# A change to a kernel

A Trainium2 kernel in Tile. Each change is traced through the code before it is run; then its result is given, and at the end why.

## The inputs

From the reference program:

~~~python
D_MODEL = 2048
BATCH = 1
SEQ = 256
DEPTH = 2
N_MIXERS = 3
ROPE_THETA = 500000.0
ROPE_FRACTION = 4
Q_BLOCK = 128
NORM_EPS = 1e-6
ADA_CHUNKS = 6
FFN_HIDDEN = -(-8 * D_MODEL // (3 * 256)) * 256
DA_HEADS = D_MODEL // 128
DA_QK_DIM = 64
DA_V_DIM = 2 * DA_QK_DIM
DA_Q_COLS = DA_HEADS * 2 * DA_QK_DIM
DA_IN = 2 * DA_Q_COLS + DA_HEADS * DA_V_DIM
SSD_INNER = 2 * D_MODEL
SSD_HEAD_DIM = 64
SSD_HEADS = SSD_INNER // SSD_HEAD_DIM
SSD_GROUPS = 8
SSD_HPG = SSD_HEADS // SSD_GROUPS
SSD_STATE = 128
SSD_CONV = 4
SSD_CHUNK = 128
SSD_CONV_DIM = SSD_INNER + 2 * SSD_GROUPS * SSD_STATE
SSD_IN = SSD_INNER + SSD_CONV_DIM + SSD_HEADS
SA_HEADS = D_MODEL // 128
SA_KV_HEADS = 4
SA_HEAD_DIM = 128
SA_REP = SA_HEADS // SA_KV_HEADS
IDX_HEADS = 16
IDX_DIM = 64
TOPK_MAX = 256
SA_IN = SA_HEADS * SA_HEAD_DIM + 2 * SA_KV_HEADS * SA_HEAD_DIM + IDX_HEADS * IDX_DIM + IDX_DIM + IDX_HEADS
kernel_name = 'hybrid_diffattn_ssd_dsa_block'
~~~

The reference program's inputs, by name, type and shape:

~~~text
x: float32 [1, 256, 2048]
c: float32 [1, 2048]
positions: int32 [1, 256]
norm1_g: float32 [2, 2048]
norm2_g: float32 [2, 2048]
ada_w: float32 [2, 2048, 12288]
ada_b: float32 [2, 12288]
ffn_w_gate_up: float32 [2, 2048, 11264]
ffn_w_down: float32 [2, 5632, 2048]
da_w_in: float32 [1, 2048, 6144]
da_w_out: float32 [1, 2048, 2048]
da_q_norm_g: float32 [1, 64]
da_k_norm_g: float32 [1, 64]
da_lambda_q1: float32 [1, 64]
da_lambda_k1: float32 [1, 64]
da_lambda_q2: float32 [1, 64]
da_lambda_k2: float32 [1, 64]
da_subln_g: float32 [1, 128]
ssd_w_in: float32 [1, 2048, 10304]
ssd_conv_w: float32 [1, 4, 6144]
ssd_conv_b: float32 [1, 6144]
ssd_dt_bias: float32 [1, 64]
ssd_a_log: float32 [1, 64]
ssd_d_skip: float32 [1, 64]
ssd_norm_g: float32 [1, 4096]
ssd_w_out: float32 [1, 4096, 2048]
sa_w_in: float32 [0, 2048, 4176]
sa_w_out: float32 [0, 2048, 2048]
sa_q_norm_g: float32 [0, 128]
sa_k_norm_g: float32 [0, 128]
sa_idx_k_norm_g: float32 [0, 64]
~~~

## The kernel

This version passes the check below. Parts that the changes do not touch are left out, as marked.

~~~python
import math
from collections import deque
from contextlib import ExitStack
import concourse.bass as bass
import concourse.tile as tile
from concourse import mybir
from concourse.bass_isa import ReduceOp
from concourse.masks import make_identity
from concourse._compat import with_exitstack
F32 = mybir.dt.float32
F32R = mybir.dt.float32r
BF16 = mybir.dt.bfloat16
I32 = mybir.dt.int32
U16 = mybir.dt.uint16
AF = mybir.ActivationFunctionType
ALU = mybir.AluOpType
AX = mybir.AxisListType
PSUM = bass.MemoryType.PSUM
D = 2048
T = 256
F = 5632
EPS = 1e-6
NEG = -1.0e30
INV_FREQ = [1.0, 0.1939227432012558, 0.03760603070259094, 0.007292664609849453,
            0.0014142135623842478, 0.00027424818836152554, 5.3182957344688475e-05,
            1.0313385246263351e-05]
LAMBDA_INIT = 0.8 - 0.6 * math.exp(-0.3 * 0)
RAW_BUFS = 7
W_BUFS = 4
RIPE = 1
LOADS_AHEAD = 6
PACE = 4
N_EARLY = 6
EPI = 3
TURNED = 7
A_BUFS = 9
BLOCK_PAIRS = (1, 4)
ADA_UNITS = 140
METER = 10000.0
DA_RATE = 0.9
FFN_RATES = ((0.7, 0.66), (1.0, 0.5))
SSD_CHUNKS = [(512 * i, 512) for i in range(17)] + [(8704, 384), (9088, 384), (9472, 384), (9856, 448)]
def chunks_of(n, width=512):
    return [(i, width) for i in range(0, n, width)]
def unit_blocks(w, rows, chunks):
    import numpy as np
    k = w.shape[0]
    parts = []
    for col, n in chunks:
        b = w[:, col:col + n].reshape(k // rows, rows // 128, 128, n)
        parts.append(np.ascontiguousarray(b.transpose(0, 2, 1, 3)).reshape(-1))
    return np.concatenate(parts)
class Units:
    def __init__(self, flat, k, rows, chunks, offset=0):
        self.flat, self.k, self.rows = flat, k, rows
        self.at = {}
        for col, n in chunks:
            self.at[col] = (offset, n)
            offset += k * n
        self.end = offset
    def unit(self, row, col, n):
        o, width = self.at[col]
        assert n == width and row % self.rows == 0
        a = self.rows // 128
        return bass.AP(tensor=self.flat.tensor, offset=self.flat.offset + o + row * n,
                       ap=[[a * n, 128], [n, a], [1, n]])
def two_pi_parts():
    r = 2.0 * math.pi
    c1 = math.floor(r * 512.0) / 512.0
    r -= c1
    c2 = math.floor(r * 2.0 ** 21) / 2.0 ** 21
    r -= c2
    c3 = math.floor(r * 2.0 ** 33) / 2.0 ** 33
    return c1, c2, c3, r - c3
@with_exitstack
def block_kernel(ctx: ExitStack, tc: tile.TileContext, x, x_t, columns_in, ssd_columns, da_columns, c, ada_w,
                 ffn_gu, ffn_dn, da_in, da_out,
                 ssd_in, dt_bias, a_log, d_skip, ssd_out, out, upto="all"):
    nc = tc.nc
    ada_head = Units(ada_w, D, 512, chunks_of(512, 256))
    ada_first = Units(ada_w, D, 256, [(512 * i, 512) for i in range(1, 8)], ada_head.end)
    ada_rows, o = {}, ada_first.end
    for l in range(2):
        for v in range(2 - 2 * l, 6):
            ada_rows[l, v] = Units(ada_w, D, 128, chunks_of(D, 1024), o)
            o = ada_rows[l, v].end
    ffn_gu = [Units(ffn_gu, D, 256, chunks_of(2 * F), l * 2 * D * F) for l in range(2)]
    ffn_dn = [Units(ffn_dn, F, 256, chunks_of(D), l * D * F) for l in range(2)]
    da_in, da_out = Units(da_in, D, 256, chunks_of(3 * D)), Units(da_out, D, 256, chunks_of(D))
    ssd_in, ssd_out = Units(ssd_in, D, 256, SSD_CHUNKS), Units(ssd_out, 2 * D, 256, chunks_of(D))
    pe, act, dve, pool, sp = nc.tensor, nc.scalar, nc.vector, nc.gpsimd, nc.sync
    load = {"pe": 0.0, "dve": 0.0, "dma": 0.0}
    class Metered:
        def __init__(self, engine, key, cost):
            self.engine, self.key, self.cost = engine, key, cost
        def __getattr__(self, name):
            fn = getattr(self.engine, name)
            def issue(dst, *a, **k):
                load[self.key] += self.cost(dst, a, k)
                return fn(dst, *a, **k)
            return issue
    def columns(ap):
        n = 1
        for d in ap.shape[1:]:
            n *= d
        return n
    pe = Metered(pe, "pe", lambda d, a, k: columns(d) * (0.42 if a and a[0].dtype == F32R else 0.84) + 3)
    dve = Metered(dve, "dve", lambda d, a, k: columns(d) * 1.04 + 65)
    const = ctx.enter_context(tc.tile_pool(name="const", bufs=1))
    rawp = ctx.enter_context(tc.tile_pool(name="rawp", bufs=RAW_BUFS))
    wp = ctx.enter_context(tc.tile_pool(name="wp", bufs=W_BUFS))
    actp = ctx.enter_context(tc.tile_pool(name="actp", bufs=4))
    rowp = ctx.enter_context(tc.tile_pool(name="rowp", bufs=1))
    t2 = ctx.enter_context(tc.tile_pool(name="t2", bufs=4))
    sm = ctx.enter_context(tc.tile_pool(name="sm", bufs=16))
    psum = ctx.enter_context(tc.tile_pool(name="psum", bufs=4, space=PSUM))
    ctx.enter_context(tc.manual_schedule())
    def bank(tag):
        return psum.tile([128, 512], F32, tag=tag, name=tag, bufs={"mm": 4, "wk": 3, "po": 1}[tag])
    def tmp(name="tmp"):
        return t2.tile([128, 512], F32, tag="t2", name=name)
    def small(n, name="sm"):
        return sm.tile([128, 8], F32, tag="sm", name=name)[:, :n]
    def bcast(ap1, n):
        return bass.AP(tensor=ap1.tensor, offset=ap1.offset, ap=[[0, 128], [1, n]])
    fifo = deque()
    lagging = []
    waiting = {"u": 0, "a": 0}
    limit = {"u": W_BUFS, "a": 4}
    jobs = deque()
    ripe = deque()
    ada = {"rate": 0.0, "acc": 0.0}
    free = {"wk": 3, "po": 1, "epi": EPI, "e0": 3, "e1": 1, "on": 1}
    def take(what, n=1):
        while free[what] < n:
            yield
        free[what] -= n
    def give(what, n=1):
        free[what] += n
    active = []
    apart = []
    pending = deque()
    gap = {"n": 0}
    hurry = []
    def step_all():
        for gs in (active, apart):
            for g in list(gs):
                if next(g, StopIteration) is StopIteration:
                    gs.remove(g)
        gap["n"] -= 1
        if pending and gap["n"] <= 0 and pending[0][0]():
            _, g, n = pending.popleft()
            gap["n"] = n
            if next(g, StopIteration) is not StopIteration:
                active.append(g)
    def room():
        if not ada.get("metered"):
            return True
        if max(load["dve"] + 1200.0 * len(ripe), load["dma"]) > load["pe"] + ada["metered"]:
            return False
        return True
    def tick():
# ... lines 163 to 167 left out
        for k in ("dve", "dma"):
            load[k] = max(load[k], load["pe"] - 4000.0)
        while ada["acc"] >= 1.0 and len(jobs) > ada.get("floor", 0) and room():
            jobs.popleft()()
            ada["acc"] -= 1.0
# ... lines 173 to 175 left out
    def flush_jobs(left=0):
        while len(jobs) > left:
            jobs.popleft()()
            while ripe:
                ripe.popleft()[1]()
        while ripe:
            ripe.popleft()[1]()
    def flush_steps():
        while active or pending:
            step_all()
    def step_until(gen):
        while gen in active:
            step_all()
    def pop():
        kind, fn = fifo.popleft()
        if kind == "c":
            fn()
            return
        if waiting["u"] <= 1:
            low_parts()
        done = fn()
        waiting[kind] -= 1 if done is None else done
        if kind == "u":
            tick()
    def flush():
        low_parts()
        while fifo:
            pop()
    def call(fn):
        fifo.append(("c", fn))
    def split_unit(w, row, col, n, p=wp, at=slice(0, 2)):
        raw = rawp.tile([128, 2, 512], F32, tag="raw", name="raw")
        load["dma"] += 730.0 * (at.stop - at.start)
        sp.dma_start(raw[:, at, :n], w.unit(row, col, n)[:, at, :])
        wh = p.tile([128, 2, 512], F32R, tag="wh", name="wh", bufs=W_BUFS)
        wl = p.tile([128, 2, 512], F32R, tag="wl", name="wl", bufs=W_BUFS)
        act.copy(wh[:, at, :n], raw[:, at, :n])
        low_parts()
        lagging.append(lambda: dve.tensor_tensor(wl[:, at, :n], raw[:, at, :n], wh[:, at, :n].bitcast(F32),
                                                 op=ALU.subtract))
        return wh, wl
    def low_parts():
        while lagging:
            lagging.pop(0)()
    def push_unit(w, row, col, n, mm, at=slice(0, 2)):
        while waiting["u"] >= limit["u"]:
            pop()
        u = split_unit(w, row, col, n, at=at)
        waiting["u"] += 1
        fifo.append(("u", lambda: mm(u)))
    def push_raw(w, row, col, fn, ring, n=512):
        while waiting["a"] >= limit["a"]:
            pop()
        raw = ring.tile([128, 1024 // n, n], F32, tag="araw", name="araw", bufs=A_BUFS)
        load["dma"] += 1460.0
        sp.dma_start(raw, w.unit(row, col, n))
        waiting["a"] += 1
        fifo.append(("a", lambda: fn(raw)))
    def products(ps, hl, half, w, n, first, last, tiles=(0, 1)):
        h, l = hl
        wh, wl = w
        for a in tiles:
            k = 2 * half + a
            pe.matmul(ps[:, :n], h[:, k, :], wh[:, a, :n], start=first and a == tiles[0], stop=False)
            pe.matmul(ps[:, :n], h[:, k, :], wl[:, a, :n], start=False, stop=False)
            pe.matmul(ps[:, :n], l[:, k, :], wh[:, a, :n], start=False, stop=last and a == tiles[-1])
    def feature_products(bk, hl, half, w, n, first, last):
        h, l = hl
        wh, wl = w
        for a in range(2):
            k = 2 * half + a
            for v, m in ((wh, h), (wh, l), (wl, h)):
                for f in range(n // 128):
                    o = (f % 2) * 256
                    pe.matmul(bk()[f // 2][:, o:o + 256], v[:, a, f * 128:(f + 1) * 128],
                              m[:, k, :], start=first and a == 0 and v is wh and m is h and f % 2 == 0,
                              stop=last and a == 1 and v is wl, skip_group_check=True)
    class Block:
        def __init__(self, w, row, c1, c2, ring):
            self.g, self.u = (self.load(w, row, c) for c in (c1, c2))
            self.ring = ring
        def load(self, w, row, col):
            raw = rawp.tile([128, 2, 512], F32, tag="raw", name="raw")
            load["dma"] += 1460.0
            sp.dma_start(raw, w.unit(row, col, 512))
            return raw
        def sums(self, n):
            t = self.ring.tile([128, 2, 512], F32, tag="sums", name="sums")
            g, u = self.g, self.u
            if n == 0:
                self.a = t
                dve.tensor_tensor(t[:, 0, :], g[:, 0, :], u[:, 0, :], op=ALU.add)
                dve.tensor_tensor(t[:, 1, :], u[:, 0, :], u[:, 1, :], op=ALU.add)
            else:
                self.b = t
                dve.tensor_tensor(t[:, 0, :], self.a[:, 0, :], u[:, 1, :], op=ALU.add)
                dve.tensor_tensor(t[:, 1, :], t[:, 0, :], g[:, 1, :], op=ALU.add)
        def push(self, fns):
            for raw, at, fn in zip((self.g, self.u, self.a, self.b), (0, 1, 0, 0), fns):
# ... lines 275 to 277 left out
                wh = wp.tile([128, 2, 512], F32R, tag="wh", name="wh", bufs=W_BUFS)
                wl = wp.tile([128, 2, 512], F32R, tag="wl", name="wl", bufs=W_BUFS)
# ... lines 280 to 286 left out
        def __init__(self, tags=("mm", "mm")):
            self.tags = tags
            self.b = None
        def __call__(self):
            if self.b is None:
                self.b = [bank(t) for t in self.tags]
            return self.b
    tail = []
    def push_features(bk, hq, w, row, col, n, first, last):
        def run(u, half):
            feature_products(bk, hq(), half, u, n, first and half == 0, last and half == 1)
        for half in range(2):
            push_unit(w, row + half * 256, col, n, lambda u, half=half: run(u, half))
    def push_k4(bk, hq, w, row, col, n, first, last, keep=False, between=None):
        def run(u, half):
            def block(b):
                products(bk()[b], hq()[b], half, u, n, first and half == 0, last and half == 1)
            if keep:
                tail.append(block)
                return 0
            for b in range(2):
                block(b)
                if hurry and b == 0:
                    step_all()
            return 1
# ... lines 312 to 317 left out
    def act_tiles():
        return (actp.tile([128, 4, 256], F32R, tag="ah", name="ah"),
                actp.tile([128, 4, 256], F32R, tag="al", name="al"))
    def blocks(hl):
        return [tuple(t[:, :, b * 128:(b + 1) * 128] for t in hl) for b in range(2)]
    def split_act(parts):
        h, l = act_tiles()
        for at, src in parts:
            act.copy(at(h), src)
            dve.tensor_tensor(at(l), src, at(h).bitcast(F32), op=ALU.subtract)
        return blocks((h, l))
    def halfwords(src, p):
        h = p.tile([128, 2, 512], U16, tag="halfwords", name="halfwords", bufs=4)
        act.copy(h, src.bitcast(U16).rearrange("p (f e) -> p e f", e=2))
        return h
    def turn(h, p):
        t = p.tile([128, 8, 128], U16, tag="turned", name="turned", bufs=4)
        sp.dma_start_transpose(t, h.rearrange("p e f -> p (e f)"))
        return t
    def words(dst, t):
        act.copy(dst.bitcast(U16).rearrange("p k (t e) -> p k t e", e=2),
                 t.rearrange("p (e k) t -> p k t e", e=2))
    ident = const.tile([128, 128], F32, name="ident")
    make_identity(nc, ident)
    cols = const.tile([128, 209], F32, name="cols")
# ... lines 343 to 345 left out
    cT = const.tile([128, 16], F32, name="cT")
    act.activation(cT, cols[:, 0:16], AF.Silu)
    xt = [const.tile([128, D], F32, name=f"x_{b}") for b in range(2)]
    xq = [[xt[b][:, q * 512:(q + 1) * 512] for q in range(4)] for b in range(2)]
    ones = const.tile([128, 1], F32, name="ones")
    dve.memset(ones, 1.0)
    neghalf = const.tile([128, 16], F32, name="neghalf")
# ... lines 353 to 356 left out
    subc = const.tile([128, 1], F32, name="subc")
    def rstd_of(ss, n, count, name, v=None):
        v = small(n, name) if v is None else v
        pool.tensor_scalar(v, ss, 1.0 / count, EPS, op0=ALU.mult, op1=ALU.add)
        pool.tensor_tensor(v, v, neghalf[:, :n], op=ALU.pow)
        return v
    sums4 = const.tile([128, 16], F32, name="sums4")
    ssq = [[sums4[:, 8 * l + 4 * b:8 * l + 4 * b + 4] for b in range(2)] for l in range(2)]
    def square_sum(src, dst):
        j = tmp("junk")
        act.activation(j, src, AF.Square, accum_out=dst)
    mods = {}
    c_rows = [rowp.tile([128, 1024], F32, tag=f"crow{i}", name=f"crow{i}") for i in range(2)]
# ... lines 370 to 374 left out
    def keep_warm(n):
        for _ in range(n):
            pe.matmul(idle[:, 0:128], ident, ident, start=True, stop=True)
    keep_warm(8)
    def copy_c_rows():
        for i, ps in enumerate(turned_c):
            act.copy(c_rows[i // 2][:, (i % 2) * 512:(i % 2 + 1) * 512], ps)
    part1 = const.tile([128, 8], F32, name="part1")
    def dot_job(layer, vec, finish, halves=(0, 1)):
        st = {}
        def unit(hf, j, i):
            def run():
                if not (i or j):
                    st[hf] = finish(hf)
                raw = rawp.tile([128, 2, 512], F32, tag="raw", name="raw")
# ... lines 390 to 392 left out
                def use():
                    t, done = st[hf]
                    dst = (part1 if i else t)[:, j:j + 1]
                    dve.scalar_tensor_tensor(rv, rv, 1.0, c_rows[i], op0=ALU.mult, op1=ALU.mult, accum_out=dst)
                    if i and j == 7:
                        dve.tensor_tensor(t, t, part1, op=ALU.add)
                        done()
# ... lines 400 to 406 left out
    def fin_column(nm, key, bias, g=None):
        whole = mods[nm, key] = const.tile([128, 16], F32, name=f"{nm}{key}")
        def begin(hf):
            sl = slice(8 * hf, 8 * hf + 8)
            t = whole[:, sl]
            def done():
                dve.tensor_tensor(t, t, bias[:, sl], op=ALU.add)
                if g is not None:
                    dve.scalar_tensor_tensor(t, t, 1.0, g[:, sl], op0=ALU.add, op1=ALU.mult)
                known.add((nm, key, hf))
            return t, done
        return begin
    gate_cols = const.tile([128, 32], F32, name="gate_cols")
    pool.memset(gate_cols, 0.0)
    gate_dram = tc.dram_tile([2, 8, 128], F32, name="gate_row")
    def fin_gate(key):
        n = ("m0", "f0", "m1", "f1").index(key)
        def begin(hf):
            t = gate_cols[:, 8 * hf:8 * hf + 8]
            def steps():
# ... lines 427 to 439 left out
                if ("G", key) not in mods:
                    mods["G", key] = rowp.tile([128, D], F32, tag="gate", name="gate")
# ... lines 442 to 446 left out
    def start(gen):
        if next(gen, StopIteration) is not StopIteration:
            active.append(gen)
        return gen
    class Norm:
        def __init__(self, par, S, Tm):
            self.par, self.S, self.Tm = par, S, Tm
            self.ps, self.r = {}, {}
            self.h, self.whole = {}, {}
        def rstd(self, b):
            s = small(1, "ssum")
            dve.tensor_reduce(s, ssq[self.par][b], axis=AX.X, op=ALU.add)
            self.r[b] = rstd_of(s, 1, D, "rstd")
        def scaled(self, b, q, on_dve=False):
            xn = tmp("xn")
            if on_dve:
                dve.tensor_scalar(xn, xq[b][q], self.r[b], None, op0=ALU.mult)
            else:
                act.mul(xn, xq[b][q], self.r[b])
            return xn
        def transposes(self, b, q, xn, tag="wk"):
            ps = bank(tag)
            for i in range(4):
                pe.transpose(ps[:, i * 128:(i + 1) * 128], xn[:, i * 128:(i + 1) * 128], ident)
            self.ps[b, q] = ps
# ... lines 472 to 491 left out
            def low():
                for a in range(2):
                    k2 = slice(2 * a, 2 * a + 2)
                    dve.tensor_tensor(l[:, k2, :], hm3[:, k2, :], h[:, k2, :].bitcast(F32), op=ALU.subtract)
# ... lines 496 to 498 left out
        def push_q(self, q, w, col, n, bk, features=False, between=None, qs=range(4)):
            if features:
                push_features(bk, lambda: self.whole[q], w, q * 512, col, n, q == qs[0], q == qs[-1])
            else:
                push_k4(bk, lambda: self.h[q], w, q * 512, col, n, q == qs[0], q == qs[-1], between=between)
        def push(self, w, col, n, bk, features=False, after=None, qs=range(4)):
            for q in qs:
                self.push_q(q, w, col, n, bk, features, qs=qs)
                if after and q == 1:
                    call(after)
    def ahead_unit(end, i):
        w, col, n = end["next"]
        end.setdefault("xs", []).append(split_unit(w, i * 256, col, n, end["xp"]))
    def cross(end, norm, w, col, n, bk, leave):
        resid, xs = end["resid"], end["xs"]
        def first(b, q, halves=(0, 1)):
            for i in halves:
                products(bk()[b], norm.h[q][b], i, xs[2 * q + i], n, q == 0 and i == 0, False)
# ... lines 517 to 526 left out
        tail[-1](1)
        waiting["u"] -= len(tail)
        tail.clear()
        norm.finish(0, 0)
# ... lines 531 to 536 left out
        def scale():
            xn[0] = norm.scaled(1, 0, True)
            xn[1] = norm.scaled(1, 1)
# ... lines 540 to 566 left out
    def cross_half(end, norm, w, col, n, bk, leave, ncol, nbk, collect):
        resid, xs = end["resid"], end["xs"]
        def first(b, q, halves=(0, 1)):
            for i in halves:
                products(bk()[b], norm.h[q][b], i, xs[2 * q + i], n, q == 0 and i == 0, q == 1 and i == 1)
# ... lines 572 to 581 left out
        tail[-1](1)
        waiting["u"] -= len(tail)
        tail.clear()
        norm.finish(0, 0)
# ... lines 586 to 590 left out
        def scale():
            xn[0] = norm.scaled(1, 0, True)
            xn[1] = norm.scaled(1, 1)
# ... lines 594 to 609 left out
    def late_norm(norm, key):
        while not all((v, key, 1) in known for v in "ST"):
# ... lines 612 to 615 left out
        for i, (b, q) in enumerate(parts):
# ... lines 617 to 622 left out
            give("wk")
    def residual(ps, b, ch, gate, par, final=False):
        t = tmp("res")
        dve.tensor_tensor(t, ps, gate[:, ch * 512:(ch + 1) * 512], op=ALU.mult)
        dve.tensor_tensor(xq[b][ch], xq[b][ch], t, op=ALU.add)
        if final:
            q = sp if ch == 3 else pool
            q.dma_start(out[0, b * 128:(b + 1) * 128, ch * 512:(ch + 1) * 512], xq[b][ch])
        else:
            square_sum(xq[b][ch], ssq[par][b][:, ch:ch + 1])
    def residuals(bk, ch, key, par, final=False, blocks=(0, 1)):
        while ("G", key, ch // 2) not in known:
            step_all()
        for b in blocks:
            residual(bk()[b], b, ch, mods["G", key], par, final)
    ph = ExitStack()
    dc = ph.enter_context(tc.tile_pool(name="dc", bufs=1))
    op_ = ph.enter_context(tc.tile_pool(name="op", bufs=8))
    pha, phs = ExitStack(), ExitStack()
    first = phs.enter_context(tc.tile_pool(name="first", bufs=1))
    held = {}
    def open_dp():
        phs.close()
        held["dp"] = pha.enter_context(tc.tile_pool(name="dp", bufs=1))
    cT32 = first.tile([128, 512], F32, name="cT32").rearrange("p (k m) -> p k m", m=32)
    dve.tensor_copy(cT32, cT[:, :, None].to_broadcast([128, 16, 32]))
    da_cols = dc.tile([128, 36], F32, name="da_cols")
# ... lines 650 to 652 left out
    lv = first.tile([128, 4, 64], F32, name="lv")
    def small_loads():
        sp.dma_start(da_cols, da_columns[:, 0:36])
        sp.dma_start(lv, da_columns[:, 36:292].rearrange("p (i d) -> p i d", i=4))
    ls = dc.tile([128, 2], F32, name="ls")
    def rotary_tables():
        posf = dc.tile([128, 18], F32, name="posf")[:, 0:2]
        dve.tensor_copy(posf, posi)
        ang = dc.tile([128, 2, 8], F32, name="ang")
# ... lines 662 to 669 left out
        for name, off in (("sin", 0.0), ("cos", 0.25)):
            t = dc.tile([128, 2, 8], F32, name=name)
            kk = dc.tile([128, 2, 8], F32, name=name + "k")
            kh = dc.tile([128, 2, 8], F32, name=name + "h")
# ... lines 674 to 699 left out
        for nm, sc in (("q", 0.125), ("k", 1.0)):
            gb, gc = gbs[nm], gcol[nm]
            A = dc.tile([128, 2, 16], F32, name=f"A{nm}")
            Bt = dc.tile([128, 2, 16], F32, name=f"B{nm}")
# ... lines 704 to 717 left out
    nlam = dc.tile([128, 1], F32, name="nlam")
    negm = dc.tile([128, 128], BF16, name="negm")
# ... lines 720 to 722 left out
    identb = dc.tile([128, 128], BF16, name="identb")
    S0 = const.tile([128, 16], F32, name="S0")
    T0 = const.tile([128, 16], F32, name="T0")
    norm_a = Norm(0, S0, T0)
    granules = [(0,), (1,)] + [(2 * g, 2 * g + 1) for g in range(1, 8)]
    last_granule = len(granules) - 1
    def push_mods(g, item):
        st = {}
        nk = len(granules[g])
        sl = slice(granules[g][0], granules[g][0] + nk)
        def products_of(tiles):
            for k, w in tiles:
                t = k % 4
                pe.matmul(st["ps"][32 * t:32 * t + 32, :256 * nk], cT32[:, k, :], w, start=(k < 4), stop=(k >= 12),
                          tile_position=(0, 32 * t), skip_group_check=True)
# ... lines 738 to 752 left out
        def finish():
            ps2 = bank("wk")
            for i in range(2 * nk):
                pe.transpose(ps2[:, i * 128:(i + 1) * 128], st["sb"][:, i * 128:(i + 1) * 128], ident)
            if g == 0:
                keep_warm(5)
            ts = small(2 * nk, "ada")
            dve.tensor_reduce(ts, ps2[:, :256 * nk].rearrange("p (i t m) -> p i t m", i=2 * nk, t=4)[:, :, :, 0],
                              axis=AX.X, op=ALU.add)
            dve.tensor_tensor(T0[:, sl], ts[:, 0:nk], b_cols[0, 0][:, sl], op=ALU.add)
            dve.tensor_tensor(S0[:, sl], ts[:, nk:2 * nk], b_cols[0, 1][:, sl], op=ALU.add)
            dve.scalar_tensor_tensor(S0[:, sl], S0[:, sl], 1.0, n1c[0][:, sl], op0=ALU.add, op1=ALU.mult)
# ... lines 765 to 771 left out
    def x_feature(k):
        return xt[k // 8][:, (k % 8) * 256:(k % 8 + 1) * 256]
    def x_quarter(q):
        return xt[q // 2][:, (q % 2) * 1024:(q % 2 + 1) * 1024]
    def token_sums():
        acc = held["sums"] = tmp("xsum")
        for q in range(4):
            sq = [op_.tile([128, 4, 128], F32, tag=("oh", "ol")[a], name=f"xsq{a}").rearrange("p a n -> p (a n)")
                  for a in range(2)]
            for a in range(2):
                act.activation(sq[a], x_quarter(q)[:, a * 512:(a + 1) * 512], AF.Square)
                if q or a:
                    dve.tensor_tensor(acc, acc if q else sq[0], sq[a], op=ALU.add)
    def token_rstd():
        ps = bank("wk")
        for b in range(2):
            for a in range(2):
                o = a * 256 + b * 128
                pe.matmul(ps[:, b:b + 1], held["sums"][:, o:o + 128], ones, start=a == 0, stop=a == 1)
        ss, r = small(2, "ss0"), small(2, "r0")
        dve.tensor_scalar(ss, ps[:, 0:2], 1.0 / D, EPS, op0=ALU.mult, op1=ALU.add)
        pool.tensor_tensor(r, ss, neghalf[:, :2], op=ALU.pow)
        held["r"] = tmp("rbc")[:, :256]
        dve.tensor_copy(held["r"].rearrange("p (b m) -> p b m", b=2), r[:, :, None].to_broadcast([128, 2, 128]))
    def scale_tokens():
        ps = held["rps"] = bank("wk")
        for b in range(2):
            o = slice(b * 128, b * 128 + 128)
            pe.matmul(ps[:, o], held["r"][:, o], ident, start=True, stop=True)
        scale_tiles(0, 1)
    def scale_tiles(k, n):
        v = x_quarter(k // 4)[:, (k % 4) * 256:(k % 4 + n) * 256].rearrange("p (k t) -> p k t", k=n)
        dve.tensor_tensor(v, v, held["rps"][:, None, 0:256].to_broadcast([128, n, 256]), op=ALU.mult)
    def norm_granule(g):
        nk, k0 = len(granules[g]), granules[g][0]
        q, o = k0 // 4, slice(k0 % 4, k0 % 4 + nk)
        if q not in norm_a.whole:
# ... lines 809 to 825 left out
    def epilogue(nm, dst, n, src):
# ... lines 827 to 835 left out
        for b in range(2):
            ss = small(8, "qss")
            dve.tensor_reduce(ss, sqs[b].rearrange("p (g d) -> p g d", d=64), axis=AX.X, op=ALU.add)
            if nm == "q":
                rs.append(rstd_of(ss, 8, 64, "rq", dc.tile([128, 8], F32, name=f"rq{n}_{b}")))
# ... lines 841 to 852 left out
        for b in range(2):
            rt = held["dp"].tile([128, 8, 16], F32, tag="rt", name="rt", bufs=2)
# ... lines 855 to 876 left out
    def complete(n, src, in_psum):
        hg, i = keys[n]
        nm = ("q", "k", "v")[i]
        def ahead():
            return hg >= 2 and (begun, ended)[i == 2][hg - 2] < 3
        if in_psum and n in (6, 7):
            tg = ("oh", "ol")[n % 2]
            tiles = [op_.tile([128, 4, 128], F32, tag=tg, name=f"late{tg}").rearrange("p a n -> p (a n)")
# ... lines 885 to 888 left out
        elif in_psum:
            while ahead():
                step_all()
            if i < 2:
                tiles = []
                for b in range(2):
                    t = held["dp"].tile([128, 512], F32, tag="qn", name="qn", bufs=2)
# ... lines 896 to 898 left out
        def steps(src=src):
            while ahead():
                yield
            if i == 2:
                v = held["dp"].tile([128, 2, 512], F32, tag="v", name="v", bufs=2)
                for b in range(2):
                    act.copy(v[:, b, :], src[b])
                ready[n] = v
            else:
                dst = held["dp"].tile([128, 4, 256], F32, tag=f"{nm}T", name=f"{nm}T", bufs=2)
                yield from epilogue(nm, dst, n, src)
# ... lines 910 to 915 left out
    def attend(hg, qb, heads):
        qT, kT = ready[index[hg, 0]], ready[index[hg, 1]]
        begun[hg] += 1
        nk, nh = (qb + 1) * 128, len(heads)
        yield from take("wk", 2)
        sc = [bank("wk"), bank("wk")]
# ... lines 922 to 938 left out
        for cc in range(2):
# ... lines 940 to 942 left out
            ex = held["dp"].tile([128, 512], F32, tag=f"e{cc}", name=f"e{cc}", bufs=(3, 1)[cc])
# ... lines 944 to 1005 left out
        on = held["dp"].tile([128, 512], F32, tag="on", name="on", bufs=1)
# ... lines 1007 to 1017 left out
        oh = op_.tile([128, 4, 128], F32R, tag="oh", name="oh")
        ol = op_.tile([128, 4, 128], F32R, tag="ol", name="ol")
# ... lines 1020 to 1029 left out
    def push_early(n, g):
# ... lines 1031 to 1033 left out
        tiles = tuple(k % 2 for k in granules[g])
# ... lines 1035 to 1039 left out
        def run(u):
            for b in range(2):
                products(bk()[b], norm_a.h[q][b], half, u, 512, not more, not keep, tiles)
            if g == last_granule:
                collect()
        push_unit(wi, k0 // 2 * 256, i * D + hg * 512, 512, run, slice(tiles[0], tiles[-1] + 1))
        def collect():
            new = n not in part
            if new:
                tg = ("oh", "ol")[n % 2]
                part[n] = [op_.tile([128, 4, 128], F32, tag=tg, name=f"part{tg}")
# ... lines 1051 to 1075 left out
    at = {"p": 0}
    finishes, done = [], []
    def normed(g):
        norm_granule(g)
        done.append(g)
    def item(i, g):
# ... lines 1082 to 1108 left out
        if i == first:
# ... lines 1110 to 1112 left out
            lead = 2 if g == 1 else 0
            span.update({"from": at["p"] - lead, "to": at["p"] + 8 - lead, "n": len(todo)})
        while todo and len(todo) * (span["to"] - span["from"]) > span["n"] * (span["to"] - at["p"]):
            push_early(*todo.popleft())
    for g in range(last_granule + 1):
# ... lines 1118 to 1122 left out
    call(lambda: ada.update(rate=0.0, acc=0.0))
    for k in range(max(2, len(todo))):
        if k == 1:
            for fn in (finishes[last_granule], low_parts, lambda: norm_granule(last_granule)):
# ... lines 1127 to 1133 left out
    def load_x():
        for b in range(2):
            sp.dma_start(xt[b], x[0, b * 128:(b + 1) * 128, :])
# ... lines 1137 to 1142 left out
        call(lambda n=n, bk=bk: complete(n, bk(), True))
# ... lines 1144 to 1157 left out
    for ch in (2, 3):
        for g in range(4):
            if (ch, g) == (3, 0):
                pha.close()
                phx = ExitStack()
                end["xp"] = phx.enter_context(tc.tile_pool(name="xp0", bufs=1))
# ... lines 1164 to 1168 left out
    def leave_da():
        phx.close()
        ph.close()
    def dump(end):
        flush()
        for b in range(2):
            for t in tail:
                t(b)
            end["resid"](b)
        end["leave"]()
        for b in range(2):
            sp.dma_start(out[0, b * 128:(b + 1) * 128, :], xt[b])
# ... lines 1181 to 1184 left out
    def ffn(layer, end, first_jobs, final):
# ... lines 1186 to 1190 left out
        def enter():
            end["leave"]()
            if layer == 0:
                ssd_consts()
            st["low"] = low.enter_context(tc.tile_pool(name=f"low{layer}", bufs=1))
            st["top"] = top.enter_context(tc.tile_pool(name=f"top{layer}", bufs=1))
            if final:
                st["ring"] = top.enter_context(tc.tile_pool(name="ring", bufs=2))
            first_jobs()
            ada.update(rate=FFN_RATES[layer][0], metered=0, floor=0)
        aT = {}
        def slot(i, name, dtype=F32):
            return st["top" if i < 5 or i == 10 else "low"].tile([128, 4, 256], dtype, tag=f"slot{i}", name=name)
        def halves(t):
            return [t.rearrange("p a n -> p (a n)")[:, b * 512:(b + 1) * 512] for b in range(2)]
        part = {}
        def keep(i, bk):
            part[i] = halves(slot(i, f"part{i}"))
            for b in range(2):
                act.copy(part[i][b], bk()[b])
        def gate_done(bk, sg, i=None):
            for b in range(2):
                t = tmp("sg")
                if i is None:
                    act.activation(t, bk()[b], AF.Silu)
                else:
                    dve.tensor_tensor(t, bk()[b], part[i][b], op=ALU.add)
                    act.activation(t, t, AF.Silu)
                sg.append(t)
        def up_done(j, bk, sg, i=None):
            for b in range(2):
                u = bk()[b]
                if i is not None:
                    dve.tensor_tensor(part[i][b], u, part[i][b], op=ALU.add)
                    u = part[i][b]
                dve.tensor_tensor(sg[b], sg[b], u, op=ALU.mult)
            apart.append(turned_back(j, sg))
# ... lines 1228 to 1247 left out
        def split(j):
            hl[j] = split_act([(lambda t, a=a: t[:, 2 * a:2 * a + 2, :], aT[j][:, 2 * a:2 * a + 2, :])
                               for a in range(2)])
        forms = {}
        def token_forms(i):
            pair = BLOCK_PAIRS[i]
            if i < 2:
                if i == 0:
                    st["forms"] = rowp.tile([128, D], F32R, tag="gate", name="forms").rearrange("p (i n) -> p i n", i=2)
                both = st["forms"][:, i]
            else:
                both = slot(9, "forms9", F32R).rearrange("p a n -> p (a n)")
            fh, fl = (both[:, 512 * v:512 * v + 512].rearrange("p (f t) -> p f t", f=4) for v in range(2))
            h, l = norm.whole[pair // 2]
            k = slice(2 * (pair % 2), 2 * (pair % 2) + 2)
            a = tmp("a").rearrange("p (k t) -> p k t", k=2)
            dve.tensor_tensor(a, h[:, k, :].bitcast(F32), l[:, k, :].bitcast(F32), op=ALU.add)
            yield
            a11, a21, a12, a22 = (a[:, m, b * 128:(b + 1) * 128] for m in range(2) for b in range(2))
            f = tmp("f").rearrange("p (f t) -> p f t", f=4)
            dve.tensor_tensor(f[:, 0, :], a21, a22, op=ALU.subtract)
            dve.tensor_tensor(f[:, 1, :], f[:, 0, :], a11, op=ALU.subtract)
            dve.tensor_tensor(f[:, 2, :], f[:, 1, :], a12, op=ALU.add)
            dve.tensor_tensor(f[:, 3, :], a11, a21, op=ALU.subtract)
            yield
            act.copy(fh, f)
            yield
            dve.tensor_tensor(fl, f, fh.bitcast(F32), op=ALU.subtract)
            forms[pair] = [(fh[:, n, :], fl[:, n, :]) for n in range(4)]
        def seven(j):
            sets = [("mm",) * 4, ("wk", "wk", "wk", "po")]
            plain, mixed = Banks(sets[j % 2 == 0]), Banks(sets[j % 2])
            place = {1: (mixed, 0), 2: (plain, 0), 3: (plain, 2), 4: (plain, 1), 5: (mixed, 1), 6: (mixed, 2),
                     7: (mixed, 3), 8: (plain, 3)}
            npl, nmx = 2 * (8 - len(BLOCK_PAIRS)), len(BLOCK_PAIRS)
            total = {n: nmx * (n != 8) + npl * (n in (2, 3, 4, 8)) for n in place}
            used = dict.fromkeys(place, 0)
            def product(n, hl, wh, wl):
                bk, i = place[n]
                ps = bk()[i]
                h, l = hl
                first = not used[n]
                used[n] += 1
                pe.matmul(ps, h, wh, start=first, stop=False)
                pe.matmul(ps, h, wl, start=False, stop=False)
                pe.matmul(ps, l, wh, start=False, stop=used[n] == total[n])
            def token(pair, b, a):
                return tuple(t[:, 2 * (pair % 2) + a, b * 128:(b + 1) * 128] for t in norm.whole[pair // 2])
            def normal(pair, up, u):
                for b in range(2):
                    for a in range(2):
                        product((2, 4, 3, 8)[2 * up + b], token(pair, b, a), u[0][:, a, :], u[1][:, a, :])
            def mixed_products(pair, items, u):
                for n, form, a in items:
                    hl = forms[pair][form] if isinstance(form, int) else token(pair, *form)
                    product(n, hl, u[0][:, a, :], u[1][:, a, :])
            e = []
            def gather():
                m = mixed()
                e.extend(tmp("e") for _ in range(4))
                act.copy(e[0], m[0])
                dve.tensor_tensor(e[1], m[2], e[0], op=ALU.add)
                dve.tensor_tensor(e[2], m[3], e[1], op=ALU.add)
                yield
                dve.tensor_tensor(e[3], m[1], e[2], op=ALU.subtract)
                dve.tensor_tensor(e[1], m[1], e[1], op=ALU.subtract)
            def close():
                p = plain()
                for b in range(2):
                    dve.tensor_tensor(e[2 * b], p[b], e[2 * b], op=ALU.add)
                    act.activation(e[2 * b], e[2 * b], AF.Silu)
                for b in range(2):
                    dve.tensor_tensor(e[1 + 2 * b], p[2 + b], e[1 + 2 * b], op=ALU.add)
                    dve.tensor_tensor(e[2 * b], e[2 * b], e[1 + 2 * b], op=ALU.mult)
                apart.append(turned_back(j, [e[0], e[2]]))
            block = None
            for pair in range(8):
                row = pair * 256
                if pair in BLOCK_PAIRS:
                    block.push([lambda u, pair=pair, items=items: mixed_products(pair, items, u)
                                for items in (((1, (0, 0), 0), (2, (0, 1), 1)), ((3, 2, 1),),
                                              ((5, 0, 0), (7, 3, 1)), ((6, 1, 0), (4, (1, 1), 1)))])
                    if pair == BLOCK_PAIRS[-1]:
                        call(lambda: start(gather()))
                else:
                    if pair + 1 in BLOCK_PAIRS:
                        block = Block(wgu, row + 256, j * 512, F + j * 512, st["ring"])
                    for up in range(2):
                        push_unit(wgu, row, up * F + j * 512, 512,
                                  lambda u, pair=pair, up=up: normal(pair, up, u))
                        if pair + 1 in BLOCK_PAIRS:
                            block.sums(up)
                if pair == 3 and j == 10:
                    call(lambda: split(0))
            call(close)
        lead = [(j, v) for j in range(5) for v in (0, 1)] + [(5, 1)]
        late = late_norm(norm, key)
        bks = [Banks() for _ in lead]
        for i, (j, v) in enumerate(lead):
            col = v * F + j * 512
            if i == 0:
                cross_half(end, norm, wgu, 0, 512, bks[0], enter, F, bks[1], lambda: keep(0, bks[0]))
                call(lambda: active.append(late))
            elif i > 1:
                norm.push(wgu, col, 512, bks[i], qs=(0, 1))
            if i:
                call(lambda i=i: keep(i, bks[i]))
        bk = Banks()
        for q in (0, 1):
            norm.push_q(q, wgu, 5 * 512, 512, bk)
        def known_all():
            low_parts()
            while jobs and not all((v, key, 1) in known for v in "ST"):
                if not [g for g in active if g is not late]:
                    flush_jobs(len(jobs) - 1)
                step_all()
            step_until(late)
        call(known_all)
        for q in (2, 3):
            norm.push_q(q, wgu, 5 * 512, 512, bk)
        sg = []
        call(lambda bk=bk, sg=sg: gate_done(bk, sg))
        call(lambda: ada.update(rate=FFN_RATES[layer][1]))
        for i, (j, v) in [(10, (5, 1))] + list(enumerate(lead))[:10]:
            bk = Banks()
            norm.push(wgu, v * F + j * 512, 512, bk, qs=(2, 3))
            if v == 0:
                sg = []
                call(lambda bk=bk, sg=sg, i=i: gate_done(bk, sg, i))
            else:
                call(lambda j=j, bk=bk, sg=sg, i=i: up_done(j, bk, sg, i))
                if final and 1 <= j <= len(BLOCK_PAIRS):
                    call(lambda j=j: start(token_forms(j - 1)))
        call(lambda: ada.update(rate=len(jobs) / 70))
        for j in range(6, 11):
            if final:
                seven(j)
                continue
            sg = []
            bk = Banks()
            norm.push(wgu, j * 512, 512, bk)
            call(lambda bk=bk, sg=sg: gate_done(bk, sg))
            bk = Banks()
            norm.push(wgu, F + j * 512, 512, bk, after=(lambda: split(0)) if j == 10 else None)
            call(lambda j=j, bk=bk, sg=sg: up_done(j, bk, sg))
            if layer == 0 and j in (6, 8):
                call(ssd_load if j == 6 else ssd_finish)
        nxt = {"next": (ssd_in, 9856, 448)}
        def down():
            flush_jobs()
            dot_job(layer, 5, fin_gate(key))
            ada["rate"] = 34 / 72
        def free_top():
            top.close()
            if not final:
                phx = ExitStack()
                nxt["xp"] = phx.enter_context(tc.tile_pool(name=f"xp{layer + 1}", bufs=1))
                nxt["leave"] = lambda: (phx.close(), low.close())
        call(down)
        bks = [Banks(t) for t in (("mm", "mm"), ("mm", "mm"), ("wk", "wk"), ("wk", "po"))]
        order = [(j, ch) for j in range(9) for ch in range(4)]
        order += [(j, ch) for j in (9, 10) for ch in range(3)] + [(9, 3), (10, 3)]
        for j, ch in order:
            if (j, ch) == (0, 2):
                call(flush_steps)
            if not final and (j, ch) in ((9, 0), (9, 1), (9, 2), (10, 0)):
                ahead_unit(nxt, ch if j == 9 else 3)
            push_k4(bks[ch], lambda j=j: hl[j], wdn, j * 512, ch * 512, 512, j == 0, j == 10, j >= 9 and ch == 3)
            if ch == 0 and j < 10:
                call(lambda j=j: split(j + 1))
            if (j, ch) == (6, 0):
                call(free_top)
            if j == 10 and ch < 3:
                if ch == 0:
                    call(flush_jobs)
                call(lambda ch=ch: residuals(bks[ch], ch, key, 0, final))
        nxt["resid"] = lambda b: residuals(bks[3], 3, key, 0, final, blocks=(b,))
        if final:
            flush()
            for b in range(2):
                for t in tail:
                    t(b)
                nxt["resid"](b)
            low.close()
        return nxt
    H = {}
    def ssd_consts():
        const2 = ctx.enter_context(tc.tile_pool(name="const2", bufs=1))
        for nm, n in (("cw0", 96), ("cw1", 96), ("cb", 80), ("dsk", 64), ("aneg", 64), ("dtb", 64)):
            H[nm] = const2.tile([128, n], F32, name=nm)
    def ssd_load():
        for nm, o, n in (("cw0", 0, 96), ("cw1", 96, 96), ("cb", 192, 80)):
            act.dma_start(H[nm], ssd_columns[:, o:o + n])
        for nm, v in (("dsk", d_skip), ("aneg", a_log), ("dtb", dt_bias)):
            act.dma_start(H[nm], bcast(v[0], 64))
    def ssd_finish():
        act.activation(H["aneg"], H["aneg"], AF.Exp)
        dve.tensor_scalar(H["aneg"], H["aneg"], -1.0, None, op0=ALU.mult)
    def jobs0():
        dot_job(1, 0, fin_column("T", "m1", b_cols[1, 0]))
        dot_job(1, 1, fin_column("S", "m1", b_cols[1, 1], n1c[1]))
        for i in range(2):
            dot_job(1, 3 + i, fins1[i], halves=(0,))
    def jobs1():
        for i in range(2):
            dot_job(1, 3 + i, fins1[i], halves=(1,))
    fins1 = [fin_column("T", "f1", b_cols[1, 3]), fin_column("S", "f1", b_cols[1, 4], n2c[1])]
    end = ffn(0, end, jobs0, False)
    if upto == "ffn0":
        dump(end)
        return
    ph, phd, phb, phq = [ExitStack() for _ in range(4)]
    S = {}
    norm = Norm(0, mods["S", "m1"], mods["T", "m1"])
    acd = tc.dram_tile([64, 256], F32, name="acd")
    def enter():
        end["leave"]()
        S["y0"] = ph.enter_context(tc.tile_pool(name="y0", bufs=1))
        sd = phd.enter_context(tc.tile_pool(name="sd", bufs=1, side="right"))
        S["cb"] = sd.tile([128, 8, 384], F32, name="cb")
        for nm in ("dt", "acum"):
            S[nm] = sd.tile([128, 2, 64], F32, name=nm)
        for nm in ("toend", "eac1"):
            S[nm] = sd.tile([128, 64], F32, name=nm)
        S["gp"] = phd.enter_context(tc.tile_pool(name="gp", bufs=1, side="right"))
        bp = S["bp"] = phb.enter_context(tc.tile_pool(name="bp", bufs=1, side="right"))
        S["all1"] = bp.tile([128, 128], F32, name="all1")
        pool.memset(S["all1"], 1.0)
        tri = S["tri"] = bp.tile([128, 128], F32, name="tri")
        pool.memset(tri, 1.0)
        pool.affine_select(out=tri, in_=tri, pattern=[[1, 128]], compare_op=ALU.is_ge, fill=0.0,
                           base=0, channel_multiplier=-1)
        S["bc"] = bp.tile([128, 16, 256], F32, name="bc")
        dot_job(1, 2, fin_gate("m1"))
        ada.update(rate=0.0)
    def tap(j, ct):
        t = H[f"cw{j // 2}"]
        i = (j % 2) * 48 + ct
        return t[:, i:i + 1]
    def conv_tile(src, d, ct):
        act.activation(d, src, AF.Identity, bias=H["cb"][:, ct:ct + 1], scale=tap(3, ct))
        for j in range(3):
            m = 3 - j
            dve.scalar_tensor_tensor(d[:, m:], src[:, :256 - m], tap(j, ct), d[:, m:], op0=ALU.mult, op1=ALU.add)
    def conv_features(banks, n, dst, cts):
        for k in range(n):
            conv_tile(banks[k // 2][:, (k % 2) * 256:(k % 2) * 256 + 256], dst[:, k, :], cts + k)
            yield
        act.activation(dst, dst, AF.Silu)
        yield
# ... lines 1498 to 1501 left out
        def transposes(p):
            ps = bank("wk")
            for i in range(min(2, n - p)):
                for b in range(2):
                    pe.transpose(ps[:, i * 256 + b * 128:i * 256 + (b + 1) * 128],
                                 dst[:, p + i, b * 128:(b + 1) * 128], ident)
            return ps
# ... lines 1509 to 1521 left out
    def step_sizes(ps):
        bp, dt, acum = S["bp"], S["dt"], S["acum"]
        xr, e, z, z2, s = [bp.tile([128, 2, 64], F32, name=f"dt_{i}") for i in range(5)]
# ... lines 1525 to 1564 left out
        at = bp.tile([64, 256], F32, name="at")
# ... lines 1566 to 1569 left out
    def state_products():
# ... lines 1571 to 1584 left out
        S["y1"] = ph.enter_context(tc.tile_pool(name="y1", bufs=1))
        S["gq"] = phq.enter_context(tc.tile_pool(name="gq", bufs=1, side="right"))
        load_decay(0)
        yield
    def hb(ap):
        return ap[:, :, None].to_broadcast([128, 8, 64])
    def h3(ap):
        return ap.rearrange("p (h d) -> p h d", d=64)
# ... lines 1593 to 1613 left out
    def x_steps(g, banks):
        gp, h0 = S["gp"], 8 * g
        xc = gp.tile([128, 4, 256], F32, tag="xc", name="xc")
# ... lines 1617 to 1620 left out
        for b in range(2):
# ... lines 1622 to 1626 left out
            if b == 0:
                while g and ("done", g - 1) not in S:
                    yield
                xdt = S["xdt", g] = gp.tile([128, 2, 512], F32, tag="xdt", name="xdt")
                xsd = S["xsd", g] = gp.tile([128, 2, 512], F32, tag="xsd", name="xsd")
# ... lines 1632 to 1634 left out
    def load_decay(g):
        abc = S["abc", g] = S["gq"].tile([128, 8, 256], F32, tag="abc", name="abc")
        pool.dma_start(abc, bass.AP(tensor=acd.tensor, offset=acd.offset + 8 * g * 256,
                                    ap=[[0, 128], [256, 8], [1, 256]]))
    def y_steps(g, banks):
# ... lines 1640 to 1642 left out
        sz = S["gq"].tile([128, 2, 512], F32, tag="sz", name="sz")
# ... lines 1644 to 1654 left out
        def masked(b):
            cbd = cb[:, g, 0:128] if b == 0 else cb[:, g, 256:384]
            dve.tensor_tensor(dec[b], dec[b], cbd[:, None, :].to_broadcast([128, 8, 128]), op=ALU.mult)
        def intra(b):
            py = bank("wk")
            for h in range(8):
                pe.matmul(py[:, h * 64:(h + 1) * 64], dec[b][:, h, :], xdt[:, b, h * 64:(h + 1) * 64],
                          start=True, stop=True)
            return py
# ... lines 1664 to 1724 left out
    def y_turned(g):
        if ("yT", g) not in S:
            S["yT", g] = S["y0" if g < 4 else "y1"].tile([128, 2, 4, 128], F32, name=f"yT{g}")
        return S["yT", g]
    def half_tiles(t):
        return t.rearrange("p k t -> p (k t)").bitcast(U16).rearrange("p (j t) -> p j t", t=128)
    def y_words(g):
        for b in range(2):
            w = tmp("yw").rearrange("p (k t) -> p k t", k=4)
            yT = S["yT", g][:, b]
            words(w, half_tiles(yT))
            dve.tensor_tensor(yT, w, H["cb"][:, 48 + 4 * g:52 + 4 * g, None].to_broadcast([128, 4, 128]), op=ALU.mult)
# ... lines 1737 to 1752 left out
                def then():
                    yield from last
                    yield from state_products()
# ... lines 1756 to 1760 left out
    def split(cp, g):
        if g == 7 and cp == 0:
            flush_steps()
        if cp == 0:
            y_words(g)
        hl[cp, g] = split_act([(lambda t, b=b: t[:, :, b * 128:(b + 1) * 128], S["yT", g][:, b]) for b in range(2)])
    call(lambda: ada.update(rate=len(jobs) / ADA_UNITS))
    for g in range(8):
        bk = Banks()
        norm.push(wi, 4096 + g * 512, 512, bk, g >= TURNED)
        def take_x(g=g, bk=bk):
            if g:
                step_until(xg[g - 1])
            xg[g] = start(x_steps(g, bk()))
# ... lines 1775 to 1777 left out
        def take_z(g=g, bk=bk):
            yg[g] = start(y_steps(g, bk()))
# ... lines 1780 to 1782 left out
    def free_work():
        phq.close()
        phd.close()
        phx = ExitStack()
        nxt["xp"] = phx.enter_context(tc.tile_pool(name="xp_s", bufs=1))
        nxt["leave"] = lambda: (phx.close(), ph.close())
# ... lines 1789 to 1819 left out
_INS = ['x', 'x_t', 'columns', 'ssd_columns', 'da_columns', 'c', 'ada_w', 'ffn_w_gate_up', 'ffn_w_down',
        'da_w_in', 'da_w_out', 'ssd_w_in', 'ssd_dt_bias', 'ssd_a_log', 'ssd_d_skip', 'ssd_w_out']
def kernel(**inputs):
# ... lines 1823 to 1843 left out
    def as_columns(v):
        return _np.asarray(v).reshape(-1, 128).T
# ... lines 1846 to 1855 left out
    ins["da_columns"] = _np.concatenate(
        [pos.view(_np.float32)] + [_np.tile(g[None, :16], (128, 1)) for g in qk] +
        [_np.tile(g, 2)[:, None] for g in qk] + [_np.tile(v[None], (128, 1)) for v in lam], axis=1)
    ins["ssd_columns"] = _np.concatenate([as_columns(inputs[k]) for k in ("ssd_conv_w", "ssd_conv_b", "ssd_norm_g")],
                                         axis=1)
    for name in _INS:
# ... lines 1862 to 1864 left out
        args.append(nc.dram_tensor(f"in_{name}", a.shape, mybir.dt.from_np(a.dtype), kind="ExternalInput").ap())
    o = nc.dram_tensor("out_0", (1, T, D), F32, kind="ExternalOutput").ap()
# ... lines 1867 to 1871 left out
~~~

## The check

Each version is built for the chip and then run in the instruction-level simulator with its race detector on. The run must end, and the outputs must be finite and agree with the reference within bounds. A version can fail by a data race, a semaphore race, a deadlock, NaN or inf, wrong values, a read of memory that it has not written, or a refusal by the build. The simulator fills memory that was never written with NaN and refuses most reads of bytes that still belong to an earlier tile. Tile gives a tile its slot at its first write; tiles of one tag take their slots in the order in which the code first writes them, while other ready work may be reordered; a deadlock over slots is found when the kernel is built.

## Change 1, to the kernel above

~~~diff
--- before.py
+++ after.py
@@ -34,7 +34,7 @@
 EPI = 3
 TURNED = 7
 A_BUFS = 9
-BLOCK_PAIRS = (1, 4)
+BLOCK_PAIRS = (1, 3, 5)
 ADA_UNITS = 140
 METER = 10000.0
 DA_RATE = 0.9
~~~

### Trace

1. The diff has one hunk. `BLOCK_PAIRS` goes from `(1, 4)` to `(1, 3, 5)`. It reaches only the `final` FFN: among others the counts `npl`, `nmx` and `total`, the `Block` objects (`raw`, ring tag `sums`), the condition `1 <= j <= len(BLOCK_PAIRS)`, the start of `gather`, and `token_forms(i)`, where i = 2 now takes `slot(9, "forms9", F32R)`.

2. Do the accumulation counts still close? `npl = 2 * (8 - 3)` = 10 and `nmx` = 3. `normal` runs for pairs 0, 2, 4, 6 and 7, giving each of n = 2, 4, 3, 8 two products per pair, so ten. Each block pair issues 1, 2, 3, 5, 7, 6 and 4 once. Totals are therefore 13 for 2, 3 and 4, 10 for 8, and 3 for 1, 5, 6 and 7. `stop=used[n] == total[n]` fires exactly on the last product, and `start` on the first. Each place is a bank of its own, so no zero region is shared.

3. Does the closer spacing break the `sums` ring, `bufs=2`? The pair 1 block writes a and b. Pair 3's block is made at pair 2, and its first `sums(0)` comes after a `push_unit`. `split_unit` calls `low_parts()`, so lagging subtractions of earlier weight copies are emitted before that. The body of `Block.push` is partly left out. On the printed lines the spacing of one ordinary pair leaves the old sums with no pending lagging reader.

4. Block loading is unchanged in depth: two `raw` tiles across two `push_unit` calls, now at pairs 0, 2 and 4. No two consecutive pairs are block pairs, so `block` is never overwritten before its push. `gather` starts after pair 5, and four ordinary units of pairs 6 and 7 remain before `close`; it needs one more step.

5. Does the third form have legal shapes? `slot(9)` is `[128, 4, 256]`, flattened to 1024 columns; `fh` takes 0:512 and `fl` 512:1024. `pair` = 5 reads `norm.whole[2]`, tiles 2 and 3, known after `step_until(late)`. Shapes are sound.

6. Who else holds tag `slot9`? `keep(i, bk)` allocates `slot(i, f"part{i}")` for every lead entry. `lead` has (j, v) at i = 2j + v, so i = 9 is (4, 1). That tile is written in the first half. Its later readers are in `up_done(4, ..., 9)`: `dve.tensor_tensor(part[i][b], u, part[i][b], op=ALU.add)` and then the multiply. `low` gives slot 9 one buffer, from `bufs=1`.

7. When is `forms9` first written? The order of the second half is i = 10, then 0 to 9. With three pairs, `start(token_forms(j - 1))` now also fires at j = 3, right after `up_done(3)`. Then come four units for i = 8 and four for i = 9, and only then `up_done(4)`. For j = 1 and 2 the target was the `gate` row, so this conflict is new.

8. `token_forms(2)` runs its add at `start`, the four subtractions or additions on the next step, and `act.copy(fh, f)` on the one after. Part of `tick` is left out, so the exact number of steps per unit is not printed; eight unit pops, each calling `tick()`, lie between. Even at a step every four units, the copy would be issued by the eighth, ahead of `up_done(4)`.

9. Could the copy simply wait for the old tile? Its slot is released only after all accesses of `part9`, including the DVE reads of `up_done(4)`. Those read `bk()[b]`, the PSUM result of the i = 9 matmuls. These need `act.copy(wh...)` for units split after the form copy. The ScalarE queue is strict FIFO, as the Trainium skill's PSUM page states, and `tc.manual_schedule()` is in force. So ACT waits for DVE, DVE for PE, and PE for later ACT copies: a cycle.

10. Could enough weights already be split to escape it? `limit["u"]` is `W_BUFS` = 4, and eight units separate start and read. A copy issued only at the last unit's tick might find them all split already.

11. Remaining places: the slot that `turned_back` uses for each `aT[j]` is left out, and no verdict rests on it.

12. Counts, shapes, ring and PSUM groups hold. The leading fault is `forms9` claiming the only `slot9` buffer before `part9` is read by `up_done(4)`. The forecast is a deadlock over that slot, found at the build; the unprinted step rate is the remaining doubt.

Verdict before the run: it deadlocks (chance of passing: 17 in 100).

### Result

The version deadlocked.

~~~text
DeadlockException: Deadlock detected!
Tile forms9_18596 (needed by I-18636, InstTensorCopy from kernel.py::1273) is waiting for a slot of tag 'slot9' of pool 'low1' (bufs=1); all of that tag's slots are held by part9_17559.
If the tiles on a line above must be live at the same time, raise bufs= for their tag or give some of them another tag.
  line 1867, in kernel: with tile.TileContext(nc) as tc:
~~~

## Trying a fix

Steps 6 to 9 found this fault: `forms9_18596` wants `slot9` of `low1`, whose one buffer `part9_17559` holds. The write must follow the last reads of `part9`, in `up_done(4)`. The third form is therefore started after that call instead of after `up_done(3)`; its storage stays.

~~~diff
--- before.py
+++ after.py
@@ -1377,6 +1377,6 @@
             else:
                 call(lambda j=j, bk=bk, sg=sg, i=i: up_done(j, bk, sg, i))
-                if final and 1 <= j <= len(BLOCK_PAIRS):
-                    call(lambda j=j: start(token_forms(j - 1)))
+                if final and j in (1, 2, 4)[:len(BLOCK_PAIRS)]:
+                    call(lambda j=j: start(token_forms(min(j - 1, 2))))
         call(lambda: ada.update(rate=len(jobs) / 70))
         for j in range(6, 11):
~~~

All reads of `part9` are now issued before the `forms9` copy, and `forms[5]` is first used five pairs into `seven(6)`, so its four stages have time. The open risk is the left-out `turned_back`: if an `aT` tile written before the last use of the forms takes slot 9, a second deadlock shows. A smaller one is `gather`, which has four units instead of six before `close`. Chance of passing: 77 in 100.

The patched version passed the check.

The run confirms that the start after `up_done(4)` removes the deadlock over the slot, and the feared second deadlock over slot 9 and the shorter room for `gather` did not break the check; the patched version was not run on a chip. The patch cures the fault and keeps all three block pairs. It gives up the overlap of the third form with the units for i = 8 and i = 9.

## Why change 1 failed

The rule that decides the case comes from Tile's slots: the one slot of a tag must be given back before the next tile's first write, so the old tile's last reader must not depend on that write or on work queued behind it. What protected these lines before the change was the length of the tuple: i was only 0 or 1, and both forms lived in the `gate` row.

On a chip. The build stops while the instructions are being ordered, so no program exists and nothing reaches a chip.

The trace in hindsight. Steps 6 and 7 decided the case and hold: step 6 found the old tile and its late readers, and step 7 the new start that precedes them. The formula i = 2j + v in step 6 is false for the last entry of `lead`, which is (5, 1) at i = 10; it gives i = 9 rightly, so nothing turned on it.

Step 8 rested on the partly left-out `tick` for the step rate. The result settles that doubt: the form copy was ordered while the old tile still held its slot. Step 3 rested on the partly left-out `Block.push`; the patched version left the `sums` ring alone and passed. The ring of waits in step 9 is likely, since the message names the held slot and not that ring.

To carry over. When a change gives an index a new value, check which branch that value takes. If the branch reuses a tag whose slots are all held, find the last reader of the tile that must make room and see that it can be issued before the new tile's first write. Starting the generator after that reader is one way to ensure this; its stages before the first write may come earlier.
